# One hybrid attention and recurrence layer with a top-four expert router

A Trainium2 kernel in raw Bass, and a series of changes to it. Each change is traced through the code, then its result is given.

The kernel projects 512 tokens, mixes them, routes each token to four of 32 experts and adds the expert rows back before a final norm. In `experts`, each of up to four rounds covers 128 rows per expert, and each expert's weights pass in 12 pieces: SP loads them into a ring of 6 raw buffers, ACT and DVE split each into a high and a low part in a ring of 4, and PE multiplies. Pool gathers each expert's rows by `next_i` and scatters the results by `this_i`. All engines run concurrently, ordered by counting semaphores whose thresholds are computed from the turn number, several of which are given a starting count to open the first turn.

## The inputs

The reference program's inputs, by name, type and shape:

~~~text
x: float32 [1, 512, 1024]
positions: int32 [1, 512]
attn_norm_w: float32 [1, 1024]
w_in: float32 [1, 1024, 3328]
shift_mu: float32 [1, 1792]
lambda_q1: float32 [1, 64]
lambda_k1: float32 [1, 64]
lambda_q2: float32 [1, 64]
lambda_k2: float32 [1, 64]
subln_w: float32 [1, 128]
rw_w0: float32 [1, 512]
rw_w2: float32 [1, 64, 512]
rw_a0: float32 [1, 512]
rw_a2: float32 [1, 64, 512]
rw_g2: float32 [1, 128, 512]
rw_k_k: float32 [1, 512]
rw_k_a: float32 [1, 512]
rw_r_k: float32 [1, 8, 64]
rw_lnx_w: float32 [1, 512]
rw_lnx_b: float32 [1, 512]
w_out: float32 [1, 1024, 1024]
ffn_norm_w: float32 [1, 1024]
router_w: float32 [1, 1024, 32]
router_b: float32 [1, 32]
mlp1_w: float32 [1, 32, 1024, 2048]
mlp1_b: float32 [1, 32, 2048]
mlp2_w: float32 [1, 32, 1024, 1024]
mlp2_b: float32 [1, 32, 1024]
final_norm_w: float32 [1024]
~~~

## The kernel

This version passes the check below. Parts that the changes do not touch are left out, as marked.

~~~python
from contextlib import ExitStack
import numpy as np
import concourse.bass as bass
from concourse import mybir
F32 = mybir.dt.float32
F32R = mybir.dt.float32r
I32 = mybir.dt.int32
U32 = mybir.dt.uint32
ALU = mybir.AluOpType
ACT = mybir.ActivationFunctionType
AX = mybir.AxisListType
P = 128
D = 1024
S = 512
NT = S // P
KT = D // P
IN_TILES = 26
HEADS = 4
CH = 64
NCH = S // CH
LEVELS = (2, 4, 8, 16, 32)
NORM_EPS = 1e-5
GN_EPS = 64e-5
LAM_INIT = 0.8 - 0.6 * 1.0
E_HALF = float(np.exp(-0.5))
EXPERTS = 32
TURNS = EXPERTS + 1
PIECES = 12
RAW = 6
RING = 4
ROUNDS = S // P
BIG = float(1 << 20)
NPAR = 10
NEG = -1e30
def constant_tables():
# ... lines 36 to 43 left out
    parts = {
# ... lines 45 to 58 left out
        "experts": np.broadcast_to(np.arange(EXPERTS)[None, :], (P, EXPERTS)),
        "pick": ((p % EXPERTS) == np.arange(TURNS)[None, :]) & (p < 2 * EXPERTS),
        "inv": inv[np.arange(P) % 32][:, None],
        "sign": np.where(np.arange(P)[:, None] % 64 < 32, -1.0, 1.0),
# ... lines 63 to 73 left out
    def __init__(self, sem, names):
        self.sem, self.names, self.next = sem, list(names), 0
    def step(self, name):
        assert self.names[self.next] == name, (self.names[self.next], name)
        self.next += 1
        return 1
    def reached(self, j, name):
        return j * len(self.names) + (self.names.index(name) + 2)
    def turn_before(self, j):
        return j * len(self.names) + 1
def build_program(nc, d, out):
    _, at = constant_tables()
    with ExitStack() as top:
        def sb(stack, name, shape, dt=F32):
            return stack.enter_context(nc.sbuf_tensor(name, shape, dt))
        def sem(name):
            return top.enter_context(nc.semaphore(name))
        psum = top.enter_context(nc.psum_tensor("psum", [P, 8, 512], F32))
# ... lines 92 to 95 left out
        def con(name, a=0, b=None):
            lo, hi = at[name]
            return cst[:, lo + a:(lo + b if b is not None else hi)]
        ident = con("ident")
        def bank(n, a=0, b=512, rows=slice(0, P)):
            return psum[rows, n, a:b]
        h2_dram = nc.dram_tensor("h2_rows", (S, D), F32, kind="Internal").ap()
        y_dram = nc.dram_tensor("expert_rows", (4 * S, D), F32, kind="Internal").ap()
        rank = sb(top, "rank", [P, NT, TURNS])
        info = sb(top, "info", [P, NT, TURNS, 4])
        flags = sb(top, "flags", [P, ROUNDS], I32)
        with ExitStack() as mixer:
# ... lines 108 to 122 left out
def project(nc, d, sb, sem, g, con, ident, psum, bank):
# ... lines 124 to 132 left out
    with ExitStack() as st:
# ... lines 134 to 148 left out
        def _(sp):
            for t in range(NT):
                sp.dma_start(x[:, t, :], x_v[:, t, :]).then_inc(s_x[t], 16)
            with sp.Fori(0, IN_TILES // 2) as i:
                for u in range(2):
                    sp.wait_ge(s_wlo, i * 2 + (u + 1))
                    sp.dma_start(w_raw[:, u], w_v[:, :, bass.ds(i * 256 + u * P, P)]).then_inc(s_w[u], 16)
        @block.gpsimd
        def _(pool):
            nc.gpsimd.dma_start(cst[:], d["cst"]).then_inc(s_cst, 16)
            nc.gpsimd.dma_start(cols[:], d["cols"]).then_inc(s_cols, 16)
            nc.gpsimd.dma_start(posi[:], d["positions"].to_broadcast([P, S])).then_inc(s_pos, 16)
            nc.gpsimd.dma_start(lam[:].rearrange("p a b -> p (a b)"), d["lam"].to_broadcast([P, 256])).then_inc(s_lam, 16)
            nc.gpsimd.memset(pall[:, :, 0:1], 0.0).then_inc(s_zero, 1)
            pool.wait_ge(s_zero, 1)
        @block.scalar
        def _(act):
            for t in range(NT):
                act.wait_ge(s_x[t], 16)
                last = nc.scalar.activation(xn[:, t, :], x[:, t, :], ACT.Square, accum_out=stat[:, t:t + 1])
            last.then_inc(s_sq, 1)
            act.wait_ge(s_sq, 1)
            act.wait_ge(s_cst, 16)
            nc.scalar.activation(stat[:, 4:8], stat[:, 0:4], ACT.Sqrt, bias=con("eps"), scale=1.0 / D).then_inc(s_sd, 1)
            act.wait_ge(s_cols, 16)
            def split(i, u):
                act.wait_ge(s_w[u], i * 16 + 16)
                act.wait_ge(s_prod, i * 2 + (u + 1))
                nc.scalar.activation(w_hi[:, u], w_raw[:, u], ACT.Copy).then_inc(s_whi, 1)
            def copy_out(n, u):
                act.wait_ge(s_prod, n + 3)
                nc.scalar.activation(pall[:, bass.ds(n, 1), 1:S + 1].rearrange("p a s -> p (a s)"), bank(u), ACT.Copy).then_inc(s_out, 1)
            split(0, 0)
            split(0, 1)
            for k in range(KT):
                act.wait_ge(s_xt, k + 1)
                nc.scalar.activation(h_hi[:, k, :], bank(k), ACT.Copy, scale=cols[:, k:k + 1]).then_inc(s_hh, 1)
            with act.Fori(1, IN_TILES // 2) as i:
                for u in range(2):
                    split(i, u)
                    copy_out(i * 2 + (u - 2), u)
            for u in range(2):
                copy_out(IN_TILES - 2 + u, u)
            act.wait_ge(s_ang, 2)
            nc.scalar.activation(cosb[:], ang[:], ACT.Sin)
            nc.scalar.activation(sinb[:], turns[:], ACT.Sin).then_inc(s_trig, 1)
            act.wait_ge(s_lam1, 2)
            nc.scalar.activation(stat[:, 18:20], stat[:, 16:18], ACT.Exp).then_inc(s_lex, 1)
        @block.vector
        def _(dve):
            nc.vector.memset(stat[:, 63:64], 0.0).then_inc(s_wlo, 2)
            dve.wait_ge(s_sd, 1)
            nc.vector.reciprocal(stat[:, 8:12], stat[:, 4:8]).then_inc(s_rstd, 1)
            dve.wait_ge(s_rstd, 1)
            for t in range(NT):
                nc.vector.tensor_scalar(xn[:, t, :], x[:, t, :], stat[:, 8 + t:9 + t], None, ALU.mult).then_inc(s_xn, 1)
            def split(i, u):
                dve.wait_ge(s_whi, i * 2 + (u + 1))
                nc.vector.tensor_tensor(w_lo[:, u], w_raw[:, u], w_hi[:, u].bitcast(F32), ALU.subtract).then_inc(s_wlo, 1)
            split(0, 0)
            split(0, 1)
            for k in range(KT):
                dve.wait_ge(s_hh, k + 1)
                nc.vector.scalar_tensor_tensor(h_lo[:, k, :], bank(k), cols[:, k:k + 1], h_hi[:, k, :].bitcast(F32),
                                               ALU.mult, ALU.subtract).then_inc(s_hl, 1)
            with dve.Fori(1, IN_TILES // 2) as i:
                for u in range(2):
                    split(i, u)
            dve.wait_ge(s_pos, 16)
            step = 0
            def chain(ins):
                nonlocal step
                step += 1
                ins.then_inc(s_rope, 1)
                dve.wait_ge(s_rope, step)
            two_pi = 2 * np.pi
            c1 = 6.28125
            c2 = float(np.float32(two_pi - c1) - np.float32(two_pi - c1) % np.float32(2.0 ** -20))
            c3 = float(two_pi - c1 - c2)
            chain(nc.vector.tensor_copy(cosb[:], posi[:]))
            chain(nc.vector.tensor_scalar(sinb[:], cosb[:], con("inv"), None, ALU.mult))
            for dst, shift in ((ang, 0.25), (turns, 0.0)):
                chain(nc.vector.tensor_scalar(cosb[:], sinb[:], float(1 / two_pi), shift, ALU.mult, ALU.add))
                chain(nc.vector.tensor_scalar(cosb[:], cosb[:], 12582912.0, None, ALU.add))
                chain(nc.vector.tensor_scalar(cosb[:], cosb[:], 12582912.0, None, ALU.subtract))
                chain(nc.vector.scalar_tensor_tensor(dst[:], cosb[:], -c1, sinb[:], ALU.mult, ALU.add))
                chain(nc.vector.scalar_tensor_tensor(dst[:], cosb[:], -c2, dst[:], ALU.mult, ALU.add))
                chain(nc.vector.scalar_tensor_tensor(dst[:], cosb[:], -c3, dst[:], ALU.mult, ALU.add))
                if shift:
                    chain(nc.vector.tensor_scalar(dst[:], dst[:], float(np.pi / 2), None, ALU.add))
                chain(nc.vector.tensor_scalar(dst[:], dst[:], 3.1415925, -3.1415925, ALU.min, ALU.max))
                nc.vector.memset(stat[:, 62:63], 0.0).then_inc(s_ang, 1)
            dve.wait_ge(s_lam, 16)
            for n in range(2):
                if n:
                    dve.wait_ge(s_lam1, n)
                nc.vector.tensor_tensor_reduce(lamp[:], lam[:, 2 * n, :], lam[:, 2 * n + 1, :], 1.0, 0.0, ALU.mult, ALU.add,
                                               stat[:, 16 + n:17 + n]).then_inc(s_lam1, 1)
            dve.wait_ge(s_lex, 1)
            chain(nc.vector.tensor_tensor(stat[:, 20:21], stat[:, 19:20], stat[:, 18:19], ALU.subtract))
            chain(nc.vector.tensor_scalar(stat[:, 21:22], stat[:, 20:21], -LAM_INIT, None, ALU.add))
            dve.wait_ge(s_trig, 1)
            chain(nc.vector.tensor_scalar(sinb[:], sinb[:], con("sign"), None, ALU.mult))
        @block.tensor
        def _(pe):
            pe.wait_ge(s_cst, 16)
            pe.wait_ge(s_xn, NT)
            for k in range(KT):
                for t in range(NT):
                    last = nc.tensor.transpose(bank(k, t * P, t * P + P), xn[:, t, k * P:(k + 1) * P], ident)
                if k == 0:
                    pe.sem_inc(s_prod, 2)
                last.then_inc(s_xt, 1)
            pe.wait_ge(s_hl, KT)
            def tile(n, i, u):
                pe.wait_ge(s_wlo, n + 3)
                for k in range(KT):
                    pairs = ((w_hi, h_hi), (w_hi, h_lo), (w_lo, h_hi))
                    for m, (w, h) in enumerate(pairs):
                        last = nc.tensor.matmul(bank(u), w[:, u, k, :], h[:, k, :], start=k == 0 and m == 0,
                                                stop=k == KT - 1 and m == 2)
                last.then_inc(s_prod, 1)
            for u in range(2):
                tile(u, 0, u)
            with pe.Fori(1, IN_TILES // 2) as i:
                for u in range(2):
                    pe.wait_ge(s_out, i * 2 + (u - 1))
                    tile(i * 2 + u, i, u)
MIX_PE = (["rope_swap", "v_turn"] + [f"{a}{i}" for i in range(NT) for a in ("score", "a_turn", "o")] + ["o_turn"]
# ... lines 278 to 281 left out
MIX_ACT = (["v_copy", "params", "v_major"] + [f"{a}{i}" for i in range(NT) for a in ("exp", "a_major")] + ["o_ss", "o_sd"]
           + ["sig", "exps", "kk_sq", "kk_norm", "e_kappa", "e_beta", "e_khat", "e_v", "x_major0", "x_major1",
              "e_akv", "e_wu0", "e_wu1", "y_sd"])
MIX_DVE = (["qc", "qs", "q", "kc", "ks", "k"]
# ... lines 286 to 292 left out
def mix(nc, d, sb, sem, st, g, con, ident, psum, bank):
    cols, stat, pall, cosb, sinb, o_t = (g[k] for k in ("cols", "stat", "pall", "cosb", "sinb", "o_t"))
    PE = Steps(sem("mix_tensor_steps"), MIX_PE)
    AC = Steps(sem("mix_scalar_steps"), MIX_ACT)
    DV = Steps(sem("mix_vector_steps"), MIX_DVE)
# ... lines 298 to 340 left out
    def tile_of(group, j, shift=1):
        return pg[:, group, bass.ds(j, 1), shift:shift + S].rearrange("p a s -> p (a s)")
    block = st.enter_context(nc.Block())
    @block.sync
    def _(sp):
        sp.dma_start(lw[:, 0, :], d["w2a2"]).then_inc(s_lora, 16)
        sp.dma_start(lw[:, 1, :], d["g2"]).then_inc(s_lora, 16)
    @block.gpsimd
    def _(pool):
        nc.gpsimd.memset(gt[:], 0.0)
        nc.gpsimd.memset(zz[:, 0, :], 0.0).then_inc(s_gp, 1)
        pool.wait_ge(s_gp, 1)
    @block.scalar
    def _(act):
# ... lines 355 to 434 left out
            def own(name):
                dve.wait_ge(DV.sem, DV.reached(j, name))
# ... lines 437 to 496 left out
            def tiles(a):
                return a.rearrange("p (t c) -> p t c", c=P)
# ... lines 499 to 570 left out
            def per_head(a):
                return a.rearrange("p (h t v) -> p h t v", h=2, v=1).to_broadcast([P, 2, NT, 64])
# ... lines 573 to 591 left out
    def _(pe):
        pe.wait_ge(AC.sem, 1)
        pe.sem_inc(PE.sem, 1)
        with pe.Fori(0, HEADS) as j:
            pe.wait_ge(DV.sem, DV.turn_before(j))
            pe.wait_ge(AC.sem, AC.turn_before(j))
            def dv(name):
                pe.wait_ge(DV.sem, DV.reached(j, name))
            def ac(name):
                pe.wait_ge(AC.sem, AC.reached(j, name))
# ... lines 602 to 727 left out
def output_and_route(nc, d, sb, sem, st, g, con, ident, psum, bank):
# ... lines 729 to 756 left out
    def flat(t):
        return psum[:, 2 * t:2 * t + 2, :].rearrange("p b n -> p (b n)")
    @block.sync
    def _(sp):
        for k in range(KT):
            sp.dma_start(wo[:, k, :], w_v[:, k, :]).then_inc(s_w[k], 16)
        for t in range(NT):
            sp.wait_ge(s_h2, t + 1)
            sp.dma_start(g["h2_dram"][t * P:(t + 1) * P, :], h2[:, t, :]).then_inc(s_store, 16)
        sp.wait_ge(s_store, 16 * NT)
    @block.gpsimd
    def _(pool):
        nc.gpsimd.dma_start(fw[:], d["ffn_norm_w"].to_broadcast([P, D])).then_inc(s_fw, 16)
        nc.gpsimd.dma_start(rw[:], d["router_w"][0].rearrange("(k p) e -> p k e", p=P)).then_inc(s_rw, 16)
        nc.gpsimd.dma_start(rb[:], d["router_b"]).then_inc(s_rw, 16)
        pool.wait_ge(s_fw, 16)
    @block.scalar
    def _(act):
        nc.scalar.activation(oh[:], o_t[:], ACT.Copy).then_inc(s_oh, 1)
        for k in range(KT):
            act.wait_ge(s_w[k], 16)
            nc.scalar.activation(wh[:, k, :], wo[:, k, :], ACT.Copy).then_inc(s_wh, 1)
        for t in range(NT):
            act.wait_ge(s_wl, KT)
            act.wait_ge(s_x2, t + 1)
            last = nc.scalar.activation(h2[:, t, :], x[:, t, :], ACT.Square, accum_out=stat[:, 24 + t:25 + t])
        last.then_inc(s_ss, 1)
        act.wait_ge(s_ss, 1)
        nc.scalar.activation(stat[:, 28:32], stat[:, 24:28], ACT.Sqrt, bias=con("eps"), scale=1.0 / D).then_inc(s_sd, 1)
        for t in range(NT):
            act.wait_ge(s_turn, t + 1)
            nc.scalar.activation(h2t[:, :, t * P:(t + 1) * P], flat(t).rearrange("p (k c) -> p k c", c=P), ACT.Copy).then_inc(s_h2t, 1)
        act.wait_ge(s_rt, 9)
        for t in range(NT):
            last = nc.scalar.activation(eg[:, t, :], lg[:, t, :], ACT.Exp, bias=r1[:, t:t + 1])
        last.then_inc(s_exp, 1)
# ... lines 793 to 797 left out
            dve.wait_ge(s_wh, k + 1)
            nc.vector.tensor_tensor(wl[:, k, :], wo[:, k, :], wh[:, k, :].bitcast(F32), ALU.subtract).then_inc(s_wl, 1)
        for t in range(NT):
            dve.wait_ge(s_acc, t + 1)
            nc.vector.tensor_tensor(x[:, t, :], flat(t), x[:, t, :], ALU.add).then_inc(s_x2, 1)
        nc.vector.memset(info[:], 0.0)
        nc.vector.memset(rank[:], -1e6)
        dve.wait_ge(s_sd, 1)
        nc.vector.reciprocal(stat[:, 32:36], stat[:, 28:32]).then_inc(s_rs, 1)
        dve.wait_ge(s_rs, 1)
        dve.wait_ge(s_fw, 16)
        for t in range(NT):
            nc.vector.scalar_tensor_tensor(h2[:, t, :], x[:, t, :], stat[:, 32 + t:33 + t], fw[:], ALU.mult, ALU.mult).then_inc(s_h2, 1)
        n = 0
        def chain(ins):
            nonlocal n
            n += 1
            ins.then_inc(s_rt, 1)
            dve.wait_ge(s_rt, n)
        dve.wait_ge(s_log, 1)
        chain(nc.vector.tensor_copy(lg[:], bank(0, 0, NT * EXPERTS).rearrange("p (t e) -> p t e", e=EXPERTS)))
        for t in range(NT):
            nc.vector.max(top8[:, t, :], lg[:, t, :]).then_inc(s_rt, 1)
        n += NT
        dve.wait_ge(s_rt, n)
        for t in range(NT - 1):
            nc.vector.max_index(idx8[:, t, :], top8[:, t, :], lg[:, t, :]).then_inc(s_rt, 1)
        n += NT - 1
        nc.vector.max_index(idx8[:, NT - 1, :], top8[:, NT - 1, :], lg[:, NT - 1, :])
        chain(nc.vector.tensor_scalar(r1[:, 0:4], top8[:, :, 0], -1.0, None, ALU.mult))
        chain(nc.vector.tensor_copy(idxf[:], idx8[:]))
        for j in range(4):
            last = nc.vector.tensor_tensor(one[:, j], con("experts").rearrange("p (a e) -> p a e", a=1).to_broadcast([P, NT, EXPERTS]),
                                           idxf[:, :, j:j + 1].to_broadcast([P, NT, EXPERTS]), ALU.is_equal)
        chain(last)
        chain(nc.vector.tensor_tensor(mask[:], one[:, 0], one[:, 1], ALU.add))
        chain(nc.vector.tensor_tensor(mask[:], mask[:], one[:, 2], ALU.add))
        chain(nc.vector.tensor_tensor(mask[:], mask[:], one[:, 3], ALU.add))
        nc.vector.memset(r1[:, 31:32], 0.0).then_inc(s_mask, 1)
        chain(nc.vector.scalar_tensor_tensor(which[:], one[:, 2], 2.0, one[:, 1], ALU.mult, ALU.add))
        chain(nc.vector.scalar_tensor_tensor(which[:], one[:, 3], 3.0, which[:], ALU.mult, ALU.add))
        dve.wait_ge(s_exp, 1)
        chain(nc.vector.tensor_tensor(eg[:], eg[:], mask[:], ALU.mult))
        chain(nc.vector.tensor_reduce(r1[:, 4:8], eg[:], AX.X, ALU.add))
        chain(nc.vector.reciprocal(r1[:, 8:12], r1[:, 4:8]))
        nc.vector.tensor_tensor(info[:, :, 0:EXPERTS, 2], eg[:], r1[:, 8:12].rearrange("p (t a) -> p t a", a=1).to_broadcast([P, NT, EXPERTS]),
                                ALU.mult)
        chain(nc.vector.tensor_scalar(r1[:, 12:16], con("token"), 4.0, -BIG, ALU.mult, ALU.add))
        nc.vector.tensor_tensor(info[:, :, 0:EXPERTS, 1], which[:], r1[:, 12:16].rearrange("p (t a) -> p t a", a=1).to_broadcast([P, NT, EXPERTS]),
                                ALU.add)
        chain(nc.vector.tensor_scalar(r1[:, 16:20], con("token"), -BIG, None, ALU.add))
        nc.vector.tensor_copy(info[:, :, 0:EXPERTS, 0], r1[:, 16:20].rearrange("p (t a) -> p t a", a=1).to_broadcast([P, NT, EXPERTS]))
        chain(nc.vector.tensor_scalar(which[:], mask[:], 1e6, -1e6, ALU.mult, ALU.add))
        dve.wait_ge(s_rank, 1)
        nc.vector.tensor_tensor(rank[:, :, 0:EXPERTS], which[:], bank(1, 0, NT * EXPERTS).rearrange("p (t e) -> p t e", e=EXPERTS), ALU.add)
        chain(nc.vector.tensor_reduce(r1[:, 20:21], bank(1, NT * EXPERTS, (NT + 1) * EXPERTS), AX.X, ALU.max))
        for r in range(ROUNDS):
            last = nc.vector.tensor_scalar(flags[:, r:r + 1], r1[:, 20:21], float(P * r) if r else -1.0, None, ALU.is_gt)
        chain(last)
    @block.tensor
    def _(pe):
        pe.wait_ge(s_ol, 1)
        for k in range(KT):
            pe.wait_ge(s_wl, k + 1)
            for t in range(NT):
                for c in range(2):
                    for m, (o, w) in enumerate(((oh, wh), (oh, wl), (ol, wh))):
                        last = nc.tensor.matmul(bank(2 * t + c), o[:, k, t * P:(t + 1) * P], w[:, k, c * 512:(c + 1) * 512],
                                                start=k == 0 and m == 0, stop=k == KT - 1 and m == 2)
                if k == KT - 1:
                    last.then_inc(s_acc, 1)
        for t in range(NT):
            pe.wait_ge(s_h2, t + 1)
            for k in range(KT):
                last = nc.tensor.transpose(bank(2 * t + k // 4, (k % 4) * P, (k % 4) * P + P), h2[:, t, k * P:(k + 1) * P], ident)
            last.then_inc(s_turn, 1)
        pe.wait_ge(s_h2t, NT)
        pe.wait_ge(s_rw, 32)
        for t in range(NT):
            o = bank(0, t * EXPERTS, (t + 1) * EXPERTS)
            for k in range(KT):
                nc.tensor.matmul(o, h2t[:, k, t * P:(t + 1) * P], rw[:, k, :], start=k == 0, stop=False)
            last = nc.tensor.matmul(o, con("ones")[0:1, :], rb[:], start=False, stop=True)
        last.then_inc(s_log, 1)
        pe.wait_ge(s_mask, 1)
        for t in range(NT):
            o = bank(1, t * EXPERTS, (t + 1) * EXPERTS)
            for u in range(t):
                nc.tensor.matmul(o, con("ones"), mask[:, u, :], start=u == 0, stop=False)
            nc.tensor.matmul(o, con("before"), mask[:, t, :], start=t == 0, stop=True)
        for u in range(NT):
            last = nc.tensor.matmul(bank(1, NT * EXPERTS, (NT + 1) * EXPERTS), con("ones"), mask[:, u, :], start=u == 0, stop=u == NT - 1)
        last.then_inc(s_rank, 1)
def experts(nc, d, sb, sem, st, g, con, ident, psum, bank):
    rank, info, flags = g["rank"], g["info"], g["flags"]
    raw = sb(st, "w_pieces", [P, RAW, 2, D])
    hi = sb(st, "w_pieces_hi", [P, RING, 2, D], F32R)
    lo = sb(st, "w_pieces_lo", [P, RING, 2, D], F32R)
    xg = sb(st, "xg", [P, D])
    xh = sb(st, "xh", [P, KT, P], F32R)
    xl = sb(st, "xl", [P, KT, P], F32R)
    ah = sb(st, "ah", [P, KT, P], F32R)
    al = sb(st, "al", [P, KT, P], F32R)
    gg = sb(st, "gg", [P, 512])
    uu = sb(st, "uu", [P, 512])
    sg = sb(st, "sig", [P, 512])
    av = sb(st, "av", [P, 512])
    ys = sb(st, "ys", [P, D])
    sel = sb(st, "sel", [P, NT, P])
    pick = sb(st, "pick_e", [P, P], F32R)
    bias = sb(st, "bias", [P, 3 * D], F32R)
    next_i = sb(st, "next_i", [P, 2], I32)
    next_g = sb(st, "next_g", [P, 1])
    this_i = sb(st, "this_i", [P, 1], I32)
    this_g = sb(st, "this_g", [P, 1])
    s_raw = [sem(f"piece_loaded{p}") for p in range(PIECES)]
    s_hi, s_lo, s_used = sem("piece_hi"), sem("piece_lo"), sem("piece_used")
    s_bl, s_bh, s_bias, s_z = sem("bias_loaded"), sem("bias_hi"), sem("bias_split"), sem("zeroed")
    s_sel, s_imm, s_idx, s_copy, s_pick = sem("selected"), sem("index_summed"), sem("index_ready"), sem("index_moved"), sem("bias_row_picked")
    s_gath, s_tx, s_xh, s_xl = sem("rows_gathered"), sem("rows_turned"), sem("x_hi"), sem("x_lo")
    s_g, s_u, s_sig, s_act = sem("gate_clipped"), sem("up_steps"), sem("gate_sigmoid"), sem("act_ready")
    s_ta, s_ah, s_al, s_y, s_scat = sem("act_turned"), sem("act_hi"), sem("act_lo"), sem("y_ready"), sem("rows_scattered")
    s_round, s_stored, s_part = sem("round_moved"), sem("rows_stored"), sem("dma_about_to_start")
    block = st.enter_context(nc.Block())
    def rounds(eng, run):
        with eng.Fori(0, ROUNDS) as r:
            flag = eng.value_load(flags[0:1, bass.ds(r, 1)])
            with eng.If(flag == 1):
                run(r)
    @block.sync
    def _(sp):
        for rows in (slice(0, 32), slice(32, 64)):
            for w, c0, n in (("mlp1_b", 0, 2 * D), ("mlp2_b", 2 * D, D)):
                sp.dma_start(raw[rows].rearrange("p a b n -> p (a b n)")[:, c0:c0 + n], d[w][0]).then_inc(s_bl, 16)
        sp.wait_ge(s_bias, 1)
        def run(r):
            with sp.Fori(0, EXPERTS) as e:
                for p in range(PIECES):
                    sp.wait_ge(s_lo, (r * EXPERTS + e) * PIECES + (p + 1))
                    half, k = p // 4, p % 4
                    src = (d["mlp1_w"][0][bass.ds(e, 1), k * 256:(k + 1) * 256, half * D:(half + 1) * D] if half < 2
                           else d["mlp2_w"][0][bass.ds(e, 1), k * 256:(k + 1) * 256, :])
                    sp.dma_start(raw[:, p % RAW], src.rearrange("e (r p) n -> p (e r) n", p=P)).then_inc(s_raw[p], 16)
        rounds(sp, run)
    @block.gpsimd
    def _(pool):
        nc.gpsimd.memset(xg[:], 0.0).then_inc(s_z, 1)
        pool.wait_ge(s_z, 1)
        nc.gpsimd.memset(bias[64:128, :].bitcast(F32), 0.0).then_inc(s_z, 1)
        pool.wait_ge(s_z, 2)
        pool.sem_inc(s_stored, 1)
        def part_waits():
            pool.sem_inc(s_part, 1)
        def gather(m):
            pool.wait_ge(s_idx, m + 1)
            pool.wait_ge(s_tx, m * 2 + 1)
            part_waits()
            nc.gpsimd.indirect_dma_start(xg[:], None, g["h2_dram"], bass.IndirectOffsetOnAxis(next_i[:, 0:1], 0),
                                         bounds_check=S - 1, oob_is_err=False).then_inc(s_gath, 16)
        def scatter(turn):
            pool.wait_ge(s_copy, turn + 1)
            pool.wait_ge(s_y, turn + 2)
            part_waits()
            nc.gpsimd.indirect_dma_start(g["y_dram"], bass.IndirectOffsetOnAxis(this_i[:, 0:1], 0), ys[:], None,
                                         bounds_check=4 * S - 1, oob_is_err=False).then_inc(s_scat, 16)
            pool.wait_ge(s_scat, turn * 16 + 16)
            pool.sem_inc(s_stored, 1)
        def run(r):
            gather(r * TURNS)
            gather(r * TURNS + 1)
            with pool.Fori(1, EXPERTS) as e:
                scatter(r * EXPERTS + (e - 1))
                gather(r * TURNS + (e + 1))
            scatter(r * EXPERTS + (EXPERTS - 1))
        rounds(pool, run)
    @block.scalar
    def _(act):
        act.wait_ge(s_bl, 64)
        flat = raw[:].rearrange("p a b n -> p (a b n)")
        nc.scalar.activation(bias[0:32, :], flat[0:32, 0:3 * D], ACT.Copy)
        nc.scalar.activation(hi[:].rearrange("p a b n -> p (a b n)")[32:64, 0:3 * D], flat[32:64, 0:3 * D], ACT.Copy).then_inc(s_bh, 1)
        act.wait_ge(s_bias, 1)
        act.sem_inc(s_y, 1)
        def split(turn, p):
            act.wait_ge(s_raw[p], turn * 16 + 16)
            act.wait_ge(s_used, turn * PIECES + (p + 1))
            nc.scalar.activation(hi[:, p % RING], raw[:, p % RAW], ACT.Copy).then_inc(s_hi, 1)
        def x_hi(m, q):
            act.wait_ge(s_tx, m * 2 + (q + 2))
            nc.scalar.activation(xh[:, 4 * q:4 * q + 4, :].rearrange("p a b -> p (a b)"), bank(7), ACT.Copy).then_inc(s_xh, 1)
        def sigmoid(turn, h):
            act.wait_ge(s_g, turn * 2 + (h + 1))
            nc.scalar.activation(sg[:], gg[:], ACT.Sigmoid, scale=1.702).then_inc(s_sig, 1)
        def a_hi(turn, h):
            act.wait_ge(s_ta, turn * 2 + (h + 2))
            nc.scalar.activation(ah[:, 4 * h:4 * h + 4, :].rearrange("p a b -> p (a b)"), bank(6), ACT.Copy).then_inc(s_ah, 1)
        def y_out(turn):
            act.wait_ge(s_used, turn * PIECES + (PIECES + RING))
            act.wait_ge(s_copy, turn + 1)
            act.wait_ge(s_stored, turn + 1)
            nc.scalar.activation(ys[:], psum[:, 4:6, :].rearrange("p b n -> p (b n)"), ACT.Copy, scale=this_g[:, 0:1]).then_inc(s_y, 1)
        def body(r, e, first):
            turn = r * EXPERTS + e
            for p in range(PIECES):
                split(turn, p)
                if p == 2 and not first:
                    y_out(r * EXPERTS + (e - 1))
                if p == 6:
                    sigmoid(turn, 0)
                if p == 8:
                    a_hi(turn, 0)
                if p == 9:
                    sigmoid(turn, 1)
                if p == 10:
                    a_hi(turn, 1)
                    x_hi(r * TURNS + (e + 1), 0)
                if p == 11:
                    x_hi(r * TURNS + (e + 1), 1)
        def run(r):
            for q in range(2):
                x_hi(r * TURNS, q)
            body(r, 0, True)
            with act.Fori(1, EXPERTS) as e:
                body(r, e, False)
            y_out(r * EXPERTS + (EXPERTS - 1))
        rounds(act, run)
    @block.vector
    def _(dve):
        dve.wait_ge(s_bh, 1)
        hi_flat, raw_flat = (a[:].rearrange("p a b n -> p (a b n)") for a in (hi, raw))
        nc.vector.tensor_tensor(bias[32:64, :], raw_flat[32:64, 0:3 * D], hi_flat[32:64, 0:3 * D].bitcast(F32), ALU.subtract).then_inc(s_bias, 1)
        dve.wait_ge(s_bias, 1)
        dve.sem_inc(s_lo, RAW)
        dve.sem_inc(s_round, 1)
        dve.sem_inc(s_xl, 1)
        dve.sem_inc(s_act, 1)
        dve.sem_inc(s_al, 1)
        def split(turn, p):
            dve.wait_ge(s_hi, turn * PIECES + (p + 1))
            nc.vector.tensor_tensor(lo[:, p % RING], raw[:, p % RAW], hi[:, p % RING].bitcast(F32), ALU.subtract).then_inc(s_lo, 1)
        def select(m, e):
            dve.wait_ge(s_imm, m + 1)
            nc.vector.tensor_tensor(sel[:], con("slot").rearrange("p (a n) -> p a n", a=1).to_broadcast([P, NT, P]),
                                    rank[:, :, bass.ds(e, 1)].to_broadcast([P, NT, P]), ALU.is_equal).then_inc(s_sel, 1)
        def indices(m):
            dve.wait_ge(s_imm, m + 2)
            dve.wait_ge(s_tx, m * 2 + 1)
            nc.vector.tensor_scalar(next_i[:], bank(4, 0, 2), BIG, None, ALU.add)
            nc.vector.tensor_copy(next_g[:], bank(4, 2, 3)).then_inc(s_idx, 1)
        def move_indices(turn, m):
            dve.wait_ge(s_stored, turn + 1)
            dve.wait_ge(s_idx, m + 1)
            nc.vector.tensor_copy(this_i[:], next_i[:, 1:2])
            nc.vector.tensor_copy(this_g[:], next_g[:]).then_inc(s_copy, 1)
        def pick_bias(e, used):
            dve.wait_ge(s_used, used)
            nc.vector.tensor_copy(pick[:], con("pick")[:, bass.ds(e, 1)].to_broadcast([P, P])).then_inc(s_pick, 1)
        def x_lo(m, q):
            dve.wait_ge(s_xh, m * 2 + (q + 1))
            x4 = xh[:, 4 * q:4 * q + 4, :].rearrange("p a b -> p (a b)")
            nc.vector.tensor_tensor(xl[:, 4 * q:4 * q + 4, :].rearrange("p a b -> p (a b)"), bank(7), x4.bitcast(F32),
                                    ALU.subtract).then_inc(s_xl, 1)
        def a_lo(turn, h):
            dve.wait_ge(s_ah, turn * 2 + (h + 1))
            a4 = ah[:, 4 * h:4 * h + 4, :].rearrange("p a b -> p (a b)")
            nc.vector.tensor_tensor(al[:, 4 * h:4 * h + 4, :].rearrange("p a b -> p (a b)"), bank(6), a4.bitcast(F32),
                                    ALU.subtract).then_inc(s_al, 1)
        def swiglu(turn, h):
            dve.wait_ge(s_used, turn * PIECES + (4 * h + 4 + RING))
            pair = psum[:, 2 * h:2 * h + 2, :].rearrange("p b (n two) -> p (b n) two", two=2)
            nc.vector.tensor_scalar(gg[:], pair[:, :, 0], 7.0, None, ALU.min).then_inc(s_g, 1)
            nc.vector.tensor_scalar(uu[:], pair[:, :, 1], 7.0, -7.0, ALU.min, ALU.max).then_inc(s_u, 1)
            dve.wait_ge(s_g, turn * 2 + (h + 1))
            dve.wait_ge(s_u, turn * 4 + (2 * h + 1))
            nc.vector.scalar_tensor_tensor(uu[:], uu[:], 1.0, gg[:], ALU.add, ALU.mult).then_inc(s_u, 1)
            dve.wait_ge(s_u, turn * 4 + (2 * h + 2))
            dve.wait_ge(s_sig, turn * 2 + (h + 1))
            dve.wait_ge(s_ta, turn * 2 + (h + 1))
            nc.vector.tensor_tensor(av[:], uu[:], sg[:], ALU.mult).then_inc(s_act, 1)
        def body(r, e):
            turn = r * EXPERTS + e
            m = r * TURNS + (e + 1)
            for p in range(PIECES):
                split(turn, p)
                if p == 1:
                    select(m, e + 1)
                if p == 6:
                    swiglu(turn, 0)
                if p == 7:
                    move_indices(turn, r * TURNS + e)
                    dve.wait_ge(s_copy, turn + 1)
                    indices(m)
                if p == 8:
                    a_lo(turn, 0)
                if p == 9:
                    swiglu(turn, 1)
                if p == 10:
                    a_lo(turn, 1)
                    x_lo(m, 0)
                if p == 11:
                    x_lo(m, 1)
                    pick_bias(e + 1, turn * PIECES + (9 + RING))
        def run(r):
            dve.wait_ge(s_round, r + 1)
            select(r * TURNS, 0)
            indices(r * TURNS)
            pick_bias(0, r * (EXPERTS * PIECES) + RING)
            for q in range(2):
                x_lo(r * TURNS, q)
            body(r, 0)
            with dve.Fori(1, EXPERTS) as e:
                body(r, e)
            nc.vector.tensor_scalar(rank[:], rank[:], float(-P), None, ALU.add).then_inc(s_round, 1)
        rounds(dve, run)
    @block.tensor
    def _(pe):
        pe.wait_ge(s_z, 2)
        pe.wait_ge(s_bias, 1)
        pe.sem_inc(s_used, RING)
        pe.sem_inc(s_imm, 1)
        pe.sem_inc(s_tx, 1)
        pe.sem_inc(s_ta, 1)
        def index_sum(m, e, turn):
            pe.wait_ge(s_sel, m + 1)
            pe.wait_ge(s_y, turn + 1)
            for t in range(NT):
                last = nc.tensor.matmul(bank(4, 0, 4), sel[:, t, :], info[:, t, bass.ds(e, 1), :].rearrange("p a c -> p (a c)"),
                                        start=t == 0, stop=t == NT - 1)
            last.then_inc(s_imm, 1)
        def turn_x(m, q):
            if q == 0:
                pe.wait_ge(s_gath, m * 16 + 16)
            pe.wait_ge(s_xl, m * 2 + (q + 1))
            for k in range(4):
                last = nc.tensor.transpose(bank(7, k * P, k * P + P), xg[:, (4 * q + k) * P:(4 * q + k + 1) * P], ident)
            last.then_inc(s_tx, 1)
        def turn_a(turn, h):
            pe.wait_ge(s_act, turn * 2 + (h + 2))
            pe.wait_ge(s_al, turn * 2 + (h + 1))
            for k in range(4):
                last = nc.tensor.transpose(bank(6, k * P, k * P + P), av[:, k * P:(k + 1) * P], ident)
            last.then_inc(s_ta, 1)
        def piece(turn, p, ops, b0, k0, first, last_piece):
            if first:
                for c in range(2):
                    nc.tensor.matmul(bank(b0 + c), pick[:], bias[:, (b0 + c) * 512:(b0 + c + 1) * 512], start=True, stop=False)
            pe.wait_ge(s_lo, turn * PIECES + (p + 1 + RAW))
            for r2 in range(2):
                for c in range(2):
                    w = [a[:, p % RING, r2, c * 512:(c + 1) * 512] for a in (hi, lo)]
                    a = [o[:, k0 + r2, :] for o in ops]
                    nc.tensor.matmul(bank(b0 + c), a[0], w[0], start=False, stop=False)
                    nc.tensor.matmul(bank(b0 + c), a[0], w[1], start=False, stop=False)
                    last = nc.tensor.matmul(bank(b0 + c), a[1], w[0], start=False, stop=last_piece and r2 == 1)
            last.then_inc(s_used, 1)
        def body(r, e):
            turn = r * EXPERTS + e
            m = r * TURNS + (e + 1)
            pe.wait_ge(s_xl, m * 2 + 1)
            pe.wait_ge(s_pick, m)
            pe.wait_ge(s_act, turn * 2 + 1)
            for p in range(8):
                piece(turn, p, (xh, xl), 2 * (p // 4), 2 * (p % 4), p % 4 == 0, p % 4 == 3)
                if p == 1:
                    index_sum(m, e + 1, turn)
                if p == 6:
                    turn_a(turn, 0)
            pe.wait_ge(s_al, turn * 2 + 2)
            pe.wait_ge(s_idx, m + 1)
            piece(turn, 8, (ah, al), 4, 0, True, False)
            turn_x(m, 0)
            piece(turn, 9, (ah, al), 4, 2, False, False)
            turn_a(turn, 1)
            pe.wait_ge(s_al, turn * 2 + 3)
            piece(turn, 10, (ah, al), 4, 4, False, False)
            turn_x(m, 1)
            piece(turn, 11, (ah, al), 4, 6, False, True)
        def run(r):
            index_sum(r * TURNS, 0, r * EXPERTS)
            turn_x(r * TURNS, 0)
            turn_x(r * TURNS, 1)
            body(r, 0)
            with pe.Fori(1, EXPERTS) as e:
                body(r, e)
        rounds(pe, run)
def combine(nc, d, sb, sem, st, g, con, out):
    x, stat, y_dram = g["x"], g["stat"], g["y_dram"]
    y4 = sb(st, "y4", [P, NT, 4, D])
    sqr = sb(st, "sqr", [P, D])
    fw = sb(st, "final_w", [P, D])
    s_y = [sem(f"y_loaded{t}") for t in range(NT)]
    s_fw, s_add, s_ss, s_sd, s_rs, s_o, s_out = (sem(n) for n in ("final_w_loaded", "rows_added", "x3_squared", "x3_deviation",
                                                                  "x3_rstd", "out_ready", "out_stored"))
    block = st.enter_context(nc.Block())
    @block.sync
    def _(sp):
        for t in range(NT):
            sp.dma_start(y4[:, t], y_dram[t * 4 * P:(t + 1) * 4 * P, :].rearrange("(p j) n -> p j n", j=4)).then_inc(s_y[t], 16)
        for t in range(NT):
            sp.wait_ge(s_o, t + 1)
            sp.dma_start(out[0, t * P:(t + 1) * P, :], x[:, t, :]).then_inc(s_out, 16)
        sp.wait_ge(s_out, 16 * NT)
    @block.gpsimd
    def _(pool):
        nc.gpsimd.dma_start(fw[:], d["final_norm_w"].to_broadcast([P, D])).then_inc(s_fw, 16)
    @block.scalar
    def _(act):
        for t in range(NT):
            act.wait_ge(s_add, 4 * t + 4)
            nc.scalar.activation(sqr[:], x[:, t, :], ACT.Square, accum_out=stat[:, 40 + t:41 + t]).then_inc(s_ss, 1)
            act.wait_ge(s_ss, t + 1)
            nc.scalar.activation(stat[:, 44 + t:45 + t], stat[:, 40 + t:41 + t], ACT.Sqrt, bias=con("eps"), scale=1.0 / D).then_inc(s_sd, 1)
    @block.vector
    def _(dve):
        dve.wait_ge(s_fw, 16)
        def finish(t):
            dve.wait_ge(s_sd, t + 1)
            nc.vector.reciprocal(stat[:, 48 + t:49 + t], stat[:, 44 + t:45 + t]).then_inc(s_rs, 1)
            dve.wait_ge(s_rs, t + 1)
            nc.vector.scalar_tensor_tensor(x[:, t, :], x[:, t, :], stat[:, 48 + t:49 + t], fw[:], ALU.mult, ALU.mult).then_inc(s_o, 1)
        for t in range(NT):
            dve.wait_ge(s_y[t], 16)
            for j in range(4):
                if j:
                    dve.wait_ge(s_add, 4 * t + j)
                nc.vector.tensor_tensor(x[:, t, :], x[:, t, :], y4[:, t, j, :], ALU.add).then_inc(s_add, 1)
            if t:
                finish(t - 1)
        finish(NT - 1)
def kernel(x, positions, attn_norm_w, w_in, shift_mu, lambda_q1, lambda_k1, lambda_q2, lambda_k2, subln_w, rw_w0, rw_w2,
           rw_a0, rw_a2, rw_g2, rw_k_k, rw_k_a, rw_r_k, rw_lnx_w, rw_lnx_b, w_out, ffn_norm_w, router_w, router_b,
           mlp1_w, mlp1_b, mlp2_w, mlp2_b, final_norm_w):
    import concourse.bacc as bacc
    from concourse.bass_utils import run_bass_kernel_spmd as run
    def col(a):
        return np.asarray(a).reshape(-1, P).T
# ... lines 1234 to 1248 left out
    for name, a in arrays.items():
        a = np.ascontiguousarray(a)
        feed[f"in_{name}"] = a
        d[name] = nc.dram_tensor(f"in_{name}", a.shape, mybir.dt.from_np(a.dtype), kind="ExternalInput").ap()
    out = nc.dram_tensor("out_0", (1, S, D), F32, kind="ExternalOutput").ap()
# ... lines 1254 to 1256 left out
~~~

## The check

Each version is built for the chip and then run in the instruction-level simulator with its race detector on. The run must end, and the outputs must be finite and agree with the reference within bounds. A version can fail by a data race (a PSUM bank conflict among them), a semaphore race, a deadlock, NaN or inf, wrong values, a read of memory that it has not written, or a refusal by the build. The simulator fills memory that was never written with NaN and refuses most reads of bytes that still belong to an earlier tile.

## Change 1, to the kernel above

~~~diff
--- before.py
+++ after.py
@@ -910,6 +910,7 @@
     next_g = sb(st, "next_g", [P, 1])
     this_i = sb(st, "this_i", [P, 1], I32)
     this_g = sb(st, "this_g", [P, 1])
+    parting = sb(st, "parting", [P, 1])
     s_raw = [sem(f"piece_loaded{p}") for p in range(PIECES)]
     s_hi, s_lo, s_used = sem("piece_hi"), sem("piece_lo"), sem("piece_used")
     s_bl, s_bh, s_bias, s_z = sem("bias_loaded"), sem("bias_hi"), sem("bias_split"), sem("zeroed")
@@ -917,7 +918,7 @@
     s_gath, s_tx, s_xh, s_xl = sem("rows_gathered"), sem("rows_turned"), sem("x_hi"), sem("x_lo")
     s_g, s_u, s_sig, s_act = sem("gate_clipped"), sem("up_steps"), sem("gate_sigmoid"), sem("act_ready")
     s_ta, s_ah, s_al, s_y, s_scat = sem("act_turned"), sem("act_hi"), sem("act_lo"), sem("y_ready"), sem("rows_scattered")
-    s_round, s_stored, s_part = sem("round_moved"), sem("rows_stored"), sem("dma_about_to_start")
+    s_round, s_stored = sem("round_moved"), sem("rows_stored")
     block = st.enter_context(nc.Block())
     def rounds(eng, run):
         with eng.Fori(0, ROUNDS) as r:
@@ -941,13 +942,15 @@
         rounds(sp, run)
     @block.gpsimd
     def _(pool):
+        nc.gpsimd.memset(parting[:], 0.0).then_inc(s_z, 1)
+        pool.wait_ge(s_z, 1)
         nc.gpsimd.memset(xg[:], 0.0).then_inc(s_z, 1)
-        pool.wait_ge(s_z, 1)
+        pool.wait_ge(s_z, 2)
         nc.gpsimd.memset(bias[64:128, :].bitcast(F32), 0.0).then_inc(s_z, 1)
-        pool.wait_ge(s_z, 2)
+        pool.wait_ge(s_z, 3)
         pool.sem_inc(s_stored, 1)
         def part_waits():
-            pool.sem_inc(s_part, 1)
+            nc.gpsimd.tensor_tensor(parting[:], parting[:], parting[:], ALU.mult)
         def gather(m):
             pool.wait_ge(s_idx, m + 1)
             pool.wait_ge(s_tx, m * 2 + 1)
@@ -1111,7 +1114,7 @@
         rounds(dve, run)
     @block.tensor
     def _(pe):
-        pe.wait_ge(s_z, 2)
+        pe.wait_ge(s_z, 3)
         pe.wait_ge(s_bias, 1)
         pe.sem_inc(s_used, RING)
         pe.sem_inc(s_imm, 1)
~~~

The change replaces the increment of `s_part` in `part_waits` with a multiply of a new buffer `parting` by itself, zeroes that buffer first, and raises the later `s_z` thresholds by one. Two things are to be checked: whether each multiply in `part_waits` is ordered after the previous multiply's write of `parting`, and whether `s_z` at 3 still covers the zeroing of `xg` and `bias`.

`part_waits` now issues `nc.gpsimd.tensor_tensor(parting[:], parting[:], parting[:], ALU.mult)`, which carries no `then_inc`. In round 0, `gather(0)` issues a multiply and then a DMA that adds 16 to `s_gath`. `gather(1)` issues the next multiply after `s_idx` reaches 2 and `s_tx` reaches 3. PE raises `s_tx` from 1 to 3 in `turn_x`, which first waits for `s_gath` at 16. That chain leads back to the DMA, and the DMA waits for nothing the multiply signals. The Trainium skill's GPSIMD Engine Reference states that a Pool instruction's completion does not hold back the next one. The second multiply therefore reads `parting` unordered against the first one's write, a data race. A chip would not be harmed: each core takes its own 16 partitions in turn, and every product is 0.0.

The three memsets of `parting`, `xg` and `bias` add 1 each to `s_z`, with Pool waits at 1, 2 and 3. PE waits for 3, so both zeroed operands are covered. Only the unordered multiplies break the check.

Verdict: it fails with a data race.

Result: the version failed with a data race.

~~~text
RaceCondition: Single-core race (core 0)
READ(parting) without proper synchronization with prior op WRITE(parting) which is Pool instruction #19, but this READ is only synchronized with Pool instructions through #17.
Prior Instruction I-2282 :  PL TensorTensor wait:S[rows_turned]>=R[Pool_tmp_2279] out=[dt.float32@parting_set:[[1, 128], [1, 1]]] in=[dt.float32@parting_set:[[1, 128], [1, 1]], dt.float32@parting_set:[[1, 128], [1, 1]]] op=AluOpType.mult 
Current Instruction I-2294 :  PL TensorTensor wait:S[rows_turned]>=R[Pool_tmp_2291] out=[dt.float32@parting_set:[[1, 128], [1, 1]]] in=[dt.float32@parting_set:[[1, 128], [1, 1]], dt.float32@parting_set:[[1, 128], [1, 1]]] op=AluOpType.mult 
~~~

## Change 2, to the kernel above

~~~diff
--- before.py
+++ after.py
@@ -1009,8 +1009,8 @@
                 if p == 9:
                     sigmoid(turn, 1)
                 if p == 10:
+                    x_hi(r * TURNS + (e + 1), 0)
                     a_hi(turn, 1)
-                    x_hi(r * TURNS + (e + 1), 0)
                 if p == 11:
                     x_hi(r * TURNS + (e + 1), 1)
         def run(r):
@@ -1081,22 +1081,22 @@
                 split(turn, p)
                 if p == 1:
                     select(m, e + 1)
-                if p == 6:
-                    swiglu(turn, 0)
-                if p == 7:
+                if p == 5:
                     move_indices(turn, r * TURNS + e)
                     dve.wait_ge(s_copy, turn + 1)
                     indices(m)
+                if p == 6:
+                    swiglu(turn, 0)
                 if p == 8:
                     a_lo(turn, 0)
                 if p == 9:
                     swiglu(turn, 1)
                 if p == 10:
+                    pick_bias(e + 1, turn * PIECES + (9 + RING))
+                    x_lo(m, 0)
                     a_lo(turn, 1)
-                    x_lo(m, 0)
                 if p == 11:
                     x_lo(m, 1)
-                    pick_bias(e + 1, turn * PIECES + (9 + RING))
         def run(r):
             dve.wait_ge(s_round, r + 1)
             select(r * TURNS, 0)
~~~

The change moves `move_indices` and `indices` to piece 5, moves `pick_bias` to piece 10, and puts `x_hi` and `x_lo` before `a_hi` and `a_lo` there. Two things are to be checked: whether the waits of `move_indices` and `indices` at piece 5 depend on nothing queued behind them, and whether `pick_bias` at piece 10 overwrites `pick` only after its last matmul of the turn.

At piece 5, `move_indices` needs `s_stored` at `turn + 1`: 1 at the start plus one per scatter through `turn - 1`. That scatter needs `s_copy` at `turn`, raised last turn, and `y_out(turn - 1)`, which ACT queues ahead of its own `split(turn, 5)`; turn 0 needs no scatter. Its wait for `s_idx` at `r * TURNS + e + 1` was also met earlier, by last turn's `indices` or, when `e` is 0, by the one in `run`. `indices(m)` needs `s_imm` at `m + 2`, from `index_sum` after PE's piece 1; that takes splits 0 and 1, `select(m, e + 1)` and the same `y_out`. `s_tx` at `m * 2 + 1` counts transposes of earlier rows. Nothing queued behind piece 5 is needed.

`pick` is read in pieces 0, 4 and 8. The wait at `turn * PIECES + 13` contains the starting 4, so pieces 0 to 8 have ended, since matmuls complete in program order. Piece 8 needs split 8, `a_lo(turn, 0)` and `indices(m)`, all ahead of this wait on DVE. PE runs `turn_x(m, 0)` before `turn_a(turn, 1)`, so handling `x_hi` and `x_lo` first follows PE's order and closes no circle.

Verdict: it passes the check.

Result: the version passed the check.

## Change 3, to the kernel above

~~~diff
--- before.py
+++ after.py
@@ -1041,7 +1041,7 @@
                                     rank[:, :, bass.ds(e, 1)].to_broadcast([P, NT, P]), ALU.is_equal).then_inc(s_sel, 1)
         def indices(m):
             dve.wait_ge(s_imm, m + 2)
-            dve.wait_ge(s_tx, m * 2 + 1)
+            dve.wait_ge(s_gath, m * 16 + 16)
             nc.vector.tensor_scalar(next_i[:], bank(4, 0, 2), BIG, None, ALU.add)
             nc.vector.tensor_copy(next_g[:], bank(4, 2, 3)).then_inc(s_idx, 1)
         def move_indices(turn, m):
~~~

The change makes `indices(m)` wait for `s_gath` to reach `m * 16 + 16` instead of waiting for `s_tx` to reach `m * 2 + 1`. Two things are to be checked: whether `s_gath` can reach that count before `indices(m)` has raised `s_idx` to `m + 1`, and whether `next_i` is overwritten only after the gather that reads its earlier contents has finished.

`s_gath` is raised only by the DMA in `gather`, 16 per call, so `m * 16 + 16` counts `gather(0)` through `gather(m)`. Before its DMA, `gather(m)` executes `pool.wait_ge(s_idx, m + 1)`. `s_idx` is raised only by the `tensor_copy` into `next_g` that ends `indices(m)`, behind the new wait. In round 0, `m` is 0: DVE waits for `s_gath` at 16 while it stands at 0; Pool waits for `s_idx` at 1 while it stands at 0. Each needs the other's next step, so the circle is closed on the first call.

The earlier contents of `next_i` are read by `gather(m - 1)`, whose completion brings `s_gath` to `m * 16`. The new threshold includes that gather, so the overwrite would be ordered, but it also demands one gather more, the one that reads the contents not yet written. The other engines follow: PE's `turn_x(0, 0)` needs `s_gath` at 16, ACT's `x_hi(0, 0)` needs that transpose, and SP stops after six pieces because no split raises `s_lo` beyond `RAW`. The program deadlocks.

Verdict: it deadlocks.

Result: the version deadlocked.

~~~text
DeadlockException: Deadlock detected!
simulate(): machine quiescent with 8 timeline(s) still parked — deadlock:
  Core 0: DVE waits for PL, PL waits for DVE.
  The program has branches, so an instruction said to be still to come may never run.
  Core 0: DVE is stuck at I-2668 (TensorScalarPtr, kernel.py:1045): rows_gathered (Sem186) is 0 and must be >= 16. PL I-2283 (DMACopy, kernel.py:955) would add 16, but comes 3 instructions after I-3717, where PL is stuck; 2 more instructions would add to it.
  Core 0: PL is stuck at I-3717 (FusedRegOps, just before kernel.py:955): index_ready (Sem183) is 0 and must be >= 1. DVE I-2669 (TensorCopy, kernel.py:1046) would add 1, but comes 1 instruction after I-2668, where DVE is stuck; 2 more instructions would add to it.
[cut]
~~~
